# A change to a kernel

A Trainium2 kernel in raw Bass. Each change is traced through the code before it is run; then its result is given, and at the end why.

## The inputs

From the reference program:

~~~python
D_MODEL = 1024
BATCH = 1
SEQ = 256
DEPTH = 2
N_MIXERS = 2
N_SSD = (DEPTH + 1) // 2
N_FOX = DEPTH // 2
EPS = 1e-6
SSD_EXPAND = 2
SSD_D_INNER = SSD_EXPAND * D_MODEL
SSD_HEAD_DIM = 64
SSD_HEADS = SSD_D_INNER // SSD_HEAD_DIM
SSD_GROUPS = 4
SSD_HPG = SSD_HEADS // SSD_GROUPS
SSD_STATE = 128
SSD_CONV = 4
SSD_CHUNK = 128
SSD_CONV_DIM = SSD_D_INNER + 2 * SSD_GROUPS * SSD_STATE
SSD_IN_DIM = SSD_D_INNER + SSD_CONV_DIM + SSD_HEADS
FOX_HEAD_DIM = 64
FOX_HEADS = D_MODEL // FOX_HEAD_DIM
FOX_D = FOX_HEADS * FOX_HEAD_DIM
FOX_IN_DIM = 4 * FOX_D + FOX_HEADS
Q_BLOCK = 128
D_FF = 2816
FFN_CONV = 3
DEPTH_2 = 1
N_META = 16
BLOCK = 128
MLA_HEADS = 8
QK_NOPE = 64
QK_ROPE = 32
V_HEAD = 64
Q_LORA = 256
KV_LORA = 128
ROPE_THETA = 10000.0
MLA_WIDTH = MLA_HEADS * V_HEAD
CONV_CH = 512
CONV_K = 31
CONV_WIDTH = CONV_CH
MIX_WIDTH = MLA_WIDTH + CONV_WIDTH
IN_COLS = 2 * CONV_CH + Q_LORA + KV_LORA + QK_ROPE
N_KEYS = 128
N_EXPERTS = N_KEYS * N_KEYS
PEER_HEADS = 8
def setup_inputs(seed=0):
    out = dict(first_inputs(seed))
    for name, value in second_inputs(seed + 1).items():
        if name != "x":
            out[name + "_2"] = value
    return out
def setup_inputs(seed=0):
    import zlib
    import numpy as np
    out = dict(_drawn_inputs(seed))
    spreads = {}
    factors = {'mix_norm_g': 3.358,
     'ffn_norm_g': 4.5,
     'ssd_conv_b': 3.243,
     'ssd_norm_g': 4.706,
     'fox_q_norm_g': 8.0,
     'fox_k_norm_g': 8.0,
     'ffn_conv_b': 6.569,
     'g_mix_norm_2': 3.02,
     'g_q_2': 5.916,
     'g_kv_2': 3.88,
     'conv_b_2': 3.1,
     'g_conv_ln_2': 13.636,
     'b_conv_ln_2': 13.439,
     'g_out_attn_2': 16.05,
     'g_out_conv_2': 16.586,
     'g_ffn_norm_2': 32.053,
     'g_final_2': 7.969}
    for name, (base, spread) in spreads.items():
        noise = np.random.default_rng([zlib.crc32(name.encode()), seed]).standard_normal(out[name].shape)
        drawn = base * np.exp(spread * noise) if base else spread * noise
        out[name] = __import__('jax').numpy.asarray(drawn.astype(out[name].dtype))
    for name, factor in factors.items():
        out[name] = (out[name] * factor).astype(out[name].dtype)
    return out
~~~

## The kernel

This version passes the check below. Parts that the changes do not touch are left out, as marked.

~~~python
import math
import numpy as np
import concourse.bass as bass
from concourse import mybir
F32 = mybir.dt.float32
F32R = mybir.dt.float32r
BF16 = mybir.dt.bfloat16
U32 = mybir.dt.uint32
I32 = mybir.dt.int32
ACT = mybir.ActivationFunctionType
ALU = mybir.AluOpType
AX = mybir.AxisListType
P = 128
# ... lines 14 to 21 left out
INNER = 2048
GROUPS = 4
STATE = 128
HEADS = 32
HPG = 8
HD = 64
# ... lines 28 to 95 left out
def build(nc, A, out):
# ... lines 97 to 159 left out
    xdt = sb("xdt", [P, NT, INNER])
    dec = [sb("dec0", [P, HPG, P]), sb("dec1", [P, HPG, P], at=xn_at + 8192)]
    xdst = sb("xdst", [P, HPG, HD], at=xn_at + 12288)
# ... lines 163 to 172 left out
    dtv = sb("dtv", [P, 12, NT, HEADS], at=xn_at)
# ... lines 174 to 181 left out
    DA = HD + 2
# ... lines 183 to 203 left out
    mv = sb("mv", [P, 3, MH, HD])
# ... lines 205 to 261 left out
    ps = nc.alloc_psum_tensor("ps", [P, 8, 512], F32)
# ... lines 263 to 280 left out
    def bc(ap, axis, shape):
        return ap.unsqueeze(axis).broadcast_to(shape)
# ... lines 283 to 288 left out
    def sig_a(ins, s):
        signal("a", ins, s)
    def sig_v(ins, s):
        signal("v", ins, s)
# ... lines 293 to 348 left out
    def act_split(act, q, k, g, src, xh_):
        for c in (2 * q, 2 * q + 1):
            ins = nc.scalar.activation(xh_[:, c, :], src(c), ACT.Copy, scale=cols[:, g + c:g + c + 1] if isinstance(g, int) else g[:, c:c + 1])
# ... lines 352 to 358 left out
    def act_norm(act, k, g, pending, xh_=None):
# ... lines 360 to 370 left out
        for q in range(4):
            nc.scalar.activation(h[:, 2 * q:2 * q + 2, :].rearrange("p a b -> p (a b)"), ps[:, 4 + q, :], ACT.Copy).then_inc(h_kept, 1)
# ... lines 373 to 432 left out
    def chain_mark(v, s):
        sig_v(v.memset(stat[:, 127:128], 0.0), s)
    def pe_out(pe, src, nv, u0, done0):
        def fill(n):
            pe.wait_ge(y_ready, 1 if n == 0 else max(3, n // 2 + 1))
# ... lines 438 to 451 left out
    def out_split(v, n, gain, u0, done0, bank=2):
# ... lines 453 to 456 left out
        if gain is None:
            chain_v(v.tensor_copy(oh[:, n % 2], src))
            sig_v(v.tensor_tensor(ol[:, n % 2], src, oh[:, n % 2].bitcast(F32), ALU.subtract), o_ready)
        else:
# ... lines 461 to 466 left out
            sig_v(ins, o_ready)
# ... lines 468 to 472 left out
    def split_hi(act, u, slot, rnd):
        act.wait_ge(raw_in[slot], 16 * rnd)
        act.wait_ge(unit_used, u - 2)
        nc.scalar.activation(hi[slot][:], raw[slot][:], ACT.Copy).then_inc(hi_done, 1)
# ... lines 477 to 484 left out
    cb_mm, xdt_made, row_mm, dec_ready, m_ready, y_mm, yoff_mm = (
        sem(n) for n in ("cb_mm", "xdt_made", "row_mm", "dec_ready", "m_ready", "y_mm", "yoff_mm"))
    xdst_ready, st_mm, st_ready, z_evac, y_added, gated, g_ssq, y_ready = (
        sem(n) for n in ("xdst_ready", "st_mm", "st_ready", "z_evac", "y_added", "gated", "g_ssq", "y_ready"))
# ... lines 489 to 648 left out
    def _(pe):
# ... lines 650 to 657 left out
        def cumsum():
            pe.wait_ge(da_ready, 1)
            for c in range(NT):
                pe.matmul(ps[:, 5, c * HEADS:(c + 1) * HEADS], tri[:], dtv[:, 1, c, :], start=True, stop=True)
            pe.matmul(ps[:, 5, 2 * HEADS:3 * HEADS], ones[:], dtv[:, 1, 0, :], start=True, stop=True)
            for c in range(NT):
                for part in range(3):
                    m = pe.matmul(ps[part * HEADS:(part + 1) * HEADS, 5, (c + 1) * P:(c + 2) * P], dtv[:, 1, c, :], tri[:],
                                  start=True, stop=True)
            m.then_inc(acs_mm, 1)
        def xs_turn(v):
            pe.wait_ge(xbc_silu, 4 + v + 1)
            pe.wait_ge(xs_evac, max(v, 1))
            if v >= 2:
                pe.wait_ge(xdt_made, v - 1)
# ... lines 673 to 690 left out
                    pe_squares(pe, 0, True, True)
                m = three(pe, ps[:, 0, SEQ:2 * SEQ], wh[:, k, P:2 * P], wl[:, k, P:2 * P], xc[:, k, :], xcl[:, k, :],
                          k == 0, k == KC - 1)
            m.then_inc(unit_used, 1)
        def ssd():
            pe.wait_ge(consts, 1)
            for u in range(12):
                if u == 0:
                    first_unit()
                else:
                    unit_wait(pe, u)
                    if u >= 2:
                        pe.wait_ge(xbc_conv, u - 1)
                    pe_a(pe, u % RING, [ps[:, u % 2, 0:SEQ], ps[:, u % 2, SEQ:2 * SEQ]])
                if u == 1:
                    dt_rows()
                if u == 5:
                    cumsum()
                if u == 3:
                    pe.wait_ge(xbc_silu, 2)
                    for g in range(GROUPS):
                        m = pe.transpose(ps[:, 2, g * P:(g + 1) * P], bct[:, g, 0:P], ident[:])
                    m.then_inc(bt_filled, 1)
                if u >= 5:
                    xs_turn(u - 5)
            def z_unit(n):
                unit_wait(pe, U_Z + n)
                if n < 2:
                    pe.wait_ge(xbc_conv, 11 + n)
                else:
                    pe.wait_ge(z_evac, n - 1)
                pe_b(pe, (U_Z + n) % RING, [(ps[:, n % 2, t * 256:(t + 1) * 256], t * P, P) for t in range(NT)])
            def rowbc(i):
                g, c = CORE[i]
                pe.wait_ge(acs_ready, 1)
                if i >= 1:
                    pe.wait_ge(dec_ready, i)
                for q in range(2):
                    pe.matmul(ps[:, 4 + q, :], negm[:, T2 - P:], bc(identb[:], 1, [P, 4, P]), start=True, stop=False)
                    for r in range(4 * q, 4 * q + 4):
                        hd = g * HPG + r
                        m = pe.matmul(ps[:, 4 + q, (r % 4) * P:(r % 4 + 1) * P], head_at[0:3 * HEADS, hd:hd + 1].broadcast_to([3 * HEADS, P]),
                                      sum_rows[0:3 * HEADS, c * P:(c + 1) * P], start=False, stop=r % 4 == 3)
                m.then_inc(row_mm, 1)
            def y_diag(i):
                pe.wait_ge(m_ready, i + 1)
                if i >= 1:
                    pe.wait_ge(y_added, i)
                g, c = CORE[i]
                for r in range(HPG):
                    hd = g * HPG + r
                    m = pe.matmul(ps[:, 6, r * HD:(r + 1) * HD], dec[i % 2][:, r, :], xdt[:, c, hd * HD:(hd + 1) * HD], start=True, stop=True)
                m.then_inc(y_mm, 1)
                if c == 1:
                    pe.wait_ge(st_ready, g + 1)
                    pe.matmul(ps[:, 7, :], bct[:, GROUPS + g, P:2 * P], st_t[:], start=True, stop=True).then_inc(yoff_mm, 1)
            def cb(g):
                for c in range(NT):
                    m = pe.matmul(ps[:, 2, c * P:(c + 1) * P], bct[:, g, c * P:(c + 1) * P],
                                  bct[:, GROUPS + g, c * P:(c + 1) * P], start=True, stop=True)
                m.then_inc(cb_mm, 1)
            z_unit(0)
            xs_turn(7)
            for i, (g, c) in enumerate(CORE):
                rowbc(i)
                if i >= 1:
                    y_diag(i - 1)
                if i == 0:
                    pe.wait_ge(xs_evac, 8)
                    pe.wait_ge(xdt_made, 7)
                if c == 0:
                    cb(g)
                if i < 7:
                    z_unit(i + 1)
                if i == 0:
# ... lines 766 to 771 stand in the diff
                    pe.matmul(ps[:, 3, :], b_tm[:, g, :], xdst[:].rearrange("p a b -> p (a b)"),
                              start=True, stop=True).then_inc(st_mm, 1)
            y_diag(7)
            pe_out(pe, y_tm, 8, U_SOUT, 0)
        def ffn(l, u0):
            b = l * FT
            k = 1 + 2 * l
            def up(j, u, par, slot):
                pe.wait_ge(hi_done, u + 1)
                pe.wait_ge(lo_done, u + 1)
                if not isinstance(j, int) or j >= 2:
                    pe.wait_ge(f_read, j + (b - 1))
                first = isinstance(j, int) and j == 0
                pe_a(pe, slot, [ps[:, par, 0:SEQ], ps[:, par, SEQ:2 * SEQ]], ready=4 * k if first else None,
                     middle=(lambda: pe_squares(pe, k, True, False)) if first else None)
            def down(n, half, u, slot, first_k, last_k):
                pe.wait_ge(hi_done, u + 1)
                pe.wait_ge(lo_done, u + 1)
                pe.wait_ge(f_hid, n * 2 + (b + 2))
                pair = slice(2 * half, 2 * half + 2)
                if first_k:
                    pe.wait_ge(h_kept, 4 * k)
                pe_w(pe, slot, hdh[:, pair], hdl[:, pair], first_k, last_k)
            def turn(i, half, first_k):
                up(i * 2, i * 3 + (u0 - 1), 0, (u0 + 2) % RING)
                up(i * 2 + 1, i * 3 + u0, 1, u0 % RING)
                down(i - 1, 1 - half, i * 3 + (u0 + 1), (u0 + 1) % RING, first_k, False)
            up(0, u0, 0, u0 % RING)
            up(1, u0 + 1, 1, (u0 + 1) % RING)
            turn(1, 1, True)
            turn(2, 0, False)
            with nc.tensor.Fori(1, FT // 4) as q:
                turn(q * 2 + 1, 1, False)
                turn(q * 2 + 2, 0, False)
            down(FT // 2 - 1, 0, u0 + FFN_UNITS - 1, (u0 + FFN_UNITS - 1) % RING, False, True)
        def fox():
            H = FH
            def turn(n):
                if n >= 2:
                    pe.wait_ge(t_evac, n - 1)
                b = (5, 0)[n % 2]
                for t in range(NT):
                    pe.transpose(ps[0:DA, b, t * P:(t + 1) * P], fq[:, t, n, :], ident[:])
                for t in range(NT):
                    m = pe.transpose(ps[0:DA, b, (2 + t) * P:(3 + t) * P], fk[:, t, n, :], ident[:])
                m.then_inc(t_filled, 1)
            def scores(n):
                pe.wait_ge(t_evac, n + 1)
                if n >= 2:
                    pe.wait_ge(s_exp, n - 1)
                b = 2 + n % 2
                qt = qkt[n % 2][:].rearrange("p a b -> p (a b)")
                k0, n0, n1 = SEQ, P, 2 * P
                pe.matmul(ps[:, b, 0:n0], qt[0:DA, 0:P], qt[0:DA, k0:k0 + n0], start=True, stop=False)
                pe.matmul(ps[:, b, 0:n0], identb[:], negm[:, T2 - n0:], start=False, stop=True)
                pe.matmul(ps[:, b, n0:n0 + n1], qt[0:DA, P:2 * P], qt[0:DA, k0:k0 + n1], start=True, stop=False)
                pe.matmul(ps[:, b, n0:n0 + n1], identb[:], negm[:, T2 - n1:], start=False, stop=True).then_inc(s_mm, 1)
            def turn_p(n):
                pe.wait_ge(s_exp, n + 1)
                if n >= 1:
                    pe.wait_ge(pt_evac, n)
                for i in range(3):
                    m = pe.transpose(ps[:, 4, i * P:(i + 1) * P], pr[n % 2][:, i, :], ident[:])
                m.then_inc(pt_filled, 1)
            def values(n):
                pe.wait_ge(pt_evac, n + 1)
                b = 6 + (n // 4) % 2
                if n % 4 == 0 and n >= 8:
                    pe.wait_ge(o_evac, n // 4 - 1)
                r = n % 4
                o = [ps[:, b, (t * 4 + r) * HD:(t * 4 + r + 1) * HD] for t in range(NT)]
                pt = prt[n % 2]
                val = lambda t: fv[:, t, n * HD:(n + 1) * HD]
                pe.matmul(o[0], pt[:, 0, :], val(0), start=True, stop=True)
                pe.matmul(o[1], pt[:, 1, :], val(0), start=True, stop=False)
# ... lines 847 to 912 left out
        def mla():
# ... lines 914 to 1021 left out
            def values(n):
                pe.wait_ge(mpt_evac, n + 1)
                r = n % 4
                o = [ps[:, 6 + n // 4, (t * 4 + r) * HD:(t * 4 + r + 1) * HD] for t in range(NT)]
# ... lines 1026 to 1077 left out
        def routing():
# ... lines 1079 to 1087 left out
            for n in range(NT * PH // 2):
# ... lines 1089 to 1091 left out
                for r in range(2):
                    hd = 2 * q + r
                    m = pe.matmul(ps[:, 2 + n % 2, r * 256:(r + 1) * 256], qp[:, hd, t * P:(t + 1) * P], keys[:, hd, :],
# ... lines 1095 to 1187 left out
    def _(act):
# ... lines 1189 to 1193 left out
        act.wait_ge(pool_c, 3)
        s.activation(dtv[:, 8, 0, 0:1], ones[:, 0:1], ACT.Copy)
        act.wait_ge(gain_loaded, 16)
        for q in range(4):
            act.wait_ge(x_loaded[q], 16)
            act_split(act, q, 0, COLS["mix0"], lambda c: h[:, c, :], xc[:])
        for u in range(RING):
            act.wait_ge(raw_in[u], 16)
            s.activation(hi[u][:], raw[u][:], ACT.Copy).then_inc(hi_done, 1)
            if u < 2:
                for q in (2 * u, 2 * u + 1):
                    act_square(act, q, 0, h[:, 2 * q:2 * q + 2, :].rearrange("p a b -> p (a b)"))
        def softplus_neg(e, l, src, ready, n, e_sem, l_sem):
            act.wait_ge(ready, n)
            sig_a(s.activation(e, src, ACT.Exp, scale=-1.0), e_sem)
            act.wait_ge(e_sem, 1)
            sig_a(s.activation(l, e, ACT.Ln, bias=1.0), l_sem)
        def ssd():
            def xs_out(v):
                act.wait_ge(xs_filled, v + 1)
                sig_a(s.activation(x_tm[:, :, v * 256:(v + 1) * 256],
                             ps[:, 2 + v % 2, :].rearrange("p (a b) -> p a b", a=2), ACT.Copy), xs_evac)
            for u in range(12):
                if u == 3:
                    softplus_neg(dtv[:, 2], dtv[:, 3], dtv[:, 4], dt_abs, 1, dt_e, dt_ln)
                    act.wait_ge(rows_loaded, 16)
                    sig_a(s.activation(dtv[:, 5, 0, :], rows[:, ROWS["alog"]:ROWS["alog"] + HEADS], ACT.Exp), da_exp)
                if u == 7:
                    act.wait_ge(acs_ready, 1)
                    s.activation(dtv[:, 8, 0, :], dtv[:, 7, 0, :], ACT.Exp)
                    sig_a(s.activation(dtv[:, 9], dtv[:, 6], ACT.Exp), acs_e)
                act.wait_ge(xbc_conv, u + 1)
                if u < 4:
                    dst = bct[:, 2 * u:2 * u + 2, :]
                else:
                    v = u - 4
                    if v >= 2:
                        act.wait_ge(xs_filled, v - 1)
                    dst = xsf[v % 2][:]
                sig_a(s.activation(dst, cv[u % 2][:], ACT.Silu), xbc_silu)
                act_after(act, u)
                if u == 4:
                    act.wait_ge(bt_filled, 1)
                    sig_a(s.activation(b_tm[:].rearrange("p a b -> p (a b)"), ps[:, 2, :], ACT.Copy), xs_evac)
                if u >= 5:
                    xs_out(u - 5)
            xs_out(7)
            def z_out(n):
                g = n // 2
                act.wait_ge(unit_used, U_Z + n + 1)
                if n % 2 == 1 and g >= 1:
                    act.wait_ge(gated, 2 * g)
                if n % 2 == 0 and g >= 2:
                    act.wait_ge(gated, 2 * g - 2)
                src = ps[:, n % 2, :].rearrange("p (a b) -> p a b", a=2)
                if n == 0:
                    act.wait_ge(rc_ready, 1)
                for t in range(NT):
                    dst = sz[t][:, 256:512] if n % 2 else first_half(g, t)
                    ins = s.activation(dst, src[:, t, :], ACT.Silu, scale=rc[:, t:t + 1])
                sig_a(ins, z_evac)
                act_after(act, U_Z + n)
            def squares(i):
                g, c = CORE[i]
                act.wait_ge(gated, i + 1)
                sig_a(s.activation(xdst_sq[:], y_tm[:, c, g * 512:(g + 1) * 512], ACT.Square,
                             accum_out=stat[:, 16 + i:17 + i]), g_ssq)
            def exps(i):
                g, c = CORE[i]
                act.wait_ge(row_mm, i + 1)
                if i >= 2:
                    act.wait_ge(y_mm, i - 1)
                for r in range(HPG):
                    hd = g * HPG + r
# ... lines 1268 to 1276 stand in the diff
                sig_a(s.activation(st_t[:], ps[:, 3, :], ACT.Copy), st_ready)
                if g >= 1:
                    squares(2 * g - 2)
                    squares(2 * g - 1)
                exps(2 * g + 1)
                z_out(2 * g + 1)
                if g < GROUPS - 1:
                    z_out(2 * g + 2)
            squares(6)
            squares(7)
            for n in range(7):
                act.wait_ge(unit_used, U_SOUT + n + 1)
                act_after(act, U_SOUT + n)
        xdst_sq = cbm_sq
        def ffn(l, u0):
            act_norm(act, 1 + 2 * l, COLS[f"ffn{l}"], (U_SOUT + 7, U_FOUT + 3)[l])
            b = l * FT
            def silu(j):
                act.wait_ge(f_conv, j + (b + 1))
                s.activation(fcv[:], fcv[:], ACT.Silu).then_inc(f_silu, 1)
            def after(u, slot, rnd):
                act.wait_ge(raw_in[slot], rnd * 16)
                act.wait_ge(unit_used, u - (RING - 1))
                s.activation(hi[slot][:], raw[slot][:], ACT.Copy).then_inc(hi_done, 1)
            silu(0)
            act_after(act, u0)
            silu(1)
            act_after(act, u0 + 1)
            with nc.scalar.Fori(1, FT // 2) as i:
                silu(i * 2)
                n = u0 + 2
                after(i * 3 + n, n % RING, i + (n // RING + 1))
                silu(i * 2 + 1)
                n = u0 + 3
                after(i * 3 + n, n % RING, i + (n // RING + 1))
                n = u0 + 4
                after(i * 3 + n, n % RING, i + (n // RING + 1))
        def fox():
            act.wait_ge(r_add, 5)
            act.dma_start(wf[:], A["w_f"]).then_inc(wf_loaded, 16)
            act_norm(act, 2, COLS["mix1"], U_FFN0 + FFN_UNITS - 1)
            act.dma_start(hm[:], A["meta_t"]).then_inc(meta_loaded, 16)
            def turned(n):
                act.wait_ge(t_filled, n + 1)
                if n >= 2:
                    act.wait_ge(s_mm, n - 1)
                b = (5, 0)[n % 2]
                s.activation(qkt[n % 2][0:DA, 0:2].rearrange("p a b -> p (a b)"), ps[0:DA, b, 0:SEQ], ACT.Copy, scale=gqk[0:DA, 0:1])
                sig_a(s.activation(qkt[n % 2][0:DA, 2:4].rearrange("p a b -> p (a b)"), ps[0:DA, b, SEQ:2 * SEQ], ACT.Copy), t_evac)
            def exps(n):
                act.wait_ge(s_max, n + 1)
                b = 2 + n % 2
                pm, n0, n1 = pr[n % 2][:].rearrange("p a b -> p (a b)"), P, 2 * P
                if n >= 2:
                    act.wait_ge(pt_filled, n - 1)
                st = stat[:, 32:32 + 96]
                mx, sm = st[:, 2 * (n % 4):2 * (n % 4) + 2], st[:, 16 + 2 * n:16 + 2 * n + 2]
                s.activation(pm[:, 0:n0], ps[:, b, 0:n0], ACT.Exp, bias=mx[:, 0:1], accum_out=sm[:, 0:1])
                sig_a(s.activation(pm[:, n0:n0 + n1], ps[:, b, n0:n0 + n1], ACT.Exp, bias=mx[:, 1:2],
                             accum_out=sm[:, 1:2]), s_exp)
            for n in range(16):
                if n == 15:
                    turned(0)
                    turned(1)
                act.wait_ge(unit_used, U_FQ + n + 1)
                if n == 0:
                    act.wait_ge(rc_ready, 2)
                src = ps[:, n % 2, :].rearrange("p (a b) -> p a b", a=2)
                part = n % 4
                sl = slice(part * 256, (part + 1) * 256)
                if 4 <= n < 12:
                    q = n - 4
                    if q >= 2:
                        act.wait_ge(b_sq, q - 1)
                    for t in range(NT):
                        ins = s.activation(ps[:, 2 + q % 2, t * 256:(t + 1) * 256], src[:, t, :], ACT.Square, scale=rc[:, t:t + 1])
                    sig_a(ins, q_squares)
                else:
                    dst, fn = (fg, ACT.Sigmoid) if n < 4 else (fv, ACT.Copy)
                    for t in range(NT):
                        ins = s.activation(dst[:, t, sl], src[:, t, :], fn, scale=rc[:, t:t + 1])
                    sig_a(ins, b_evac)
# ... lines 1359 to 1361 left out
            for n in range(FH):
# ... lines 1363 to 1365 left out
                for k in range(2 * n, min(2 * n + 2, CONV_K)):
                    c = COLS["cconv"] + k
                    ins = s.activation(diag[:, k, :], ident[:], ACT.Copy, scale=cols[:, c:c + 1])
# ... lines 1369 to 1372 left out
        def mla():
# ... lines 1374 to 1382 left out
            s.activation(xh[:, :, 0:META], xmh[:], ACT.Copy)
            s.activation(xl[:, :, 0:META], xml[:], ACT.Copy)
            act_after(act, U_FFN1 + FFN_UNITS - 1)
            for q in range(4):
                s.activation(h[:, 2 * q:2 * q + 2, :].rearrange("p a b -> p (a b)"), ps[:, 4 + q, :], ACT.Copy).then_inc(h_kept, 1)
# ... lines 1388 to 1391 left out
            s.activation(dgm[0:META, :], ident[0:META, 0:META], ACT.Copy, scale=rc[0:META, 2:3])
            for q, r in enumerate((0, 1, 3, 4)):
                ins = s.activation(tmp[0][:, q * P:(q + 1) * P], ident[:], ACT.Copy, scale=rc[:, r:r + 1])
            sig_a(ins, row_diag)
            act.wait_ge(unit_used, U_CQ + 1)
            act_after(act, U_CQ)
            for t in range(NT):
                sig_a(s.activation(tmp[3][:, 0:256], ps[:, 0, t * 256:(t + 1) * 256], ACT.Square, scale=rc[:, t:t + 1],
# ... lines 1400 to 1403 left out
            for i in range(3):
                m_ = META if i == 0 else P
                r = rc[0:META, 2:3] if i == 0 else rc[:, i - 1:i]
                sig_a(s.activation(tmp[3][0:m_, 256:256 + P], ps[0:m_, 1, i * 160:i * 160 + P], ACT.Square, scale=r,
                             accum_out=mst[0:m_, (44, 42, 43)[i]:(45, 43, 44)[i]]), lat_ssq)
                act.wait_ge(lat_ssq, 3 + i)
            def conv_gate(n):
# ... lines 1411 to 1413 left out
                sig_a(s.activation(tmp[3][:, 0:T2], ps[:, 5 + 2 * (n % 2), 0:T2], ACT.Sigmoid), c_sig)
# ... lines 1415 to 1417 left out
            for t in range(NT):
                act.wait_ge(uq_mm, t + 1)
                for n in range(2):
                    ins = s.activation(mq[:, t, 4 * n:4 * n + 4, :], ps[:, t * 2 + n, 0:384].rearrange("p (a b) -> p a b", a=4),
                                       ACT.Copy, scale=1.0 / math.sqrt(QD))
                sig_a(ins, uq_evac)
            conv_gate(3)
            for i in range(3):
                m_ = META if i == 0 else P
                if i == 2:
                    act.wait_ge(mkt_filled, 1)
                    sig_a(s.activation(mkt[0:QD].rearrange("p a b -> p (a b)"), ps[0:QD, 0, 0:MH * META], ACT.Copy), mkt_evac)
                act.wait_ge(ukv_mm, i + 1)
                b0 = 4 + 2 * (i % 2)
                for n in range(2):
                    src = ps[0:m_, b0 + n, :].rearrange("p (a b) -> p a b", a=4)
                    s.activation(mk[0:m_, i, 4 * n:4 * n + 4, 0:NOPE], src[:, :, 0:NOPE], ACT.Copy)
                    s.activation(mv[0:m_, i, 4 * n:4 * n + 4, :], src[:, :, NOPE:128], ACT.Copy)
                sig_a(s.activation(mk[0:m_, i, :, NOPE:QD], bc(kr[0:m_, i, :], 1, [m_, MH, ROPE]), ACT.Copy), ukv_evac)
            h0 = FH
            def turned(n):
# ... lines 1439 to 1441 left out
                sig_a(s.activation(mqt[n % 2][0:QD].rearrange("p a b -> p (a b)"), ps[0:QD, 0, :], ACT.Copy), t_evac)
            def exps(n):
# ... lines 1444 to 1449 left out
                sig_a(s.activation(pm[:, n0:n0 + n1], ps[:, b, n0:n0 + n1], ACT.Exp, bias=mx[:, 1:2],
                             accum_out=sm[:, 1:2]), s_exp)
            def p_turned(n):
# ... lines 1453 to 1455 left out
                s.activation(mpt[n % 2][:, 0:3, :].rearrange("p a b -> p (a b)"), ps[:, 4, 0:384], ACT.Copy)
                sig_a(s.activation(mpt[n % 2][0:META, 3:5, :].rearrange("p a b -> p (a b)"), ps[0:META, 5, 0:256], ACT.Copy), mpt_evac)
# ... lines 1458 to 1464 left out
            def squares(half, done):
# ... lines 1466 to 1468 left out
                sig_a(s.activation(stat[:, 8:9], mst[:, 48:49], ACT.Copy), done)
            def highs(n):
# ... lines 1471 to 1473 left out
                for kk in range(2):
                    g = COLS["gout"] + 2 * n + kk
                    ins = s.activation(oh[:, n % 2, kk], ps[:, 2 + n % 2, kk * SEQ:(kk + 1) * SEQ], ACT.Copy, scale=cols[:, g:g + 1])
# ... lines 1477 to 1483 left out
            for t in range(NT):
                act.wait_ge(ln_ready, t + 1)
                sig_a(s.activation(mix[:, t, 512:1024], ps[:, t, :], ACT.Silu), ln_silu)
# ... lines 1487 to 1494 left out
        def expert_split(m, s, f, rnd, used):
# ... lines 1496 to 1499 left out
            nc.scalar.activation(hi[s][:, q], raw[s][:, q], ACT.Copy).then_inc(e_hi_done, 1)
        def routing():
# ... lines 1502 to 1505 left out
            for n in range(4):
                act.wait_ge(unit_used, U_WQ + n + 1)
                sig_a(s.activation(qp[:, 2 * n:2 * n + 2, :].rearrange("p a b -> p (a b)"), ps[:, n % 2, :], ACT.Copy), wq_evac)
                act_after(act, U_WQ + n)
                if n == 1:
                    for q in range(4):
                        act.wait_ge(x_scaled, q + 1)
                        for c in (2 * q, 2 * q + 1):
                            ins = s.activation(xc[:, c, :], new_h(c), ACT.Copy)
# ... lines 1515 to 1519 left out
            for n in range(NT * PH // 2):
                t, q = n // 4, n % 4
                act.wait_ge(sc_mm, n + 1)
                sig_a(s.activation(sc[:, t, 4 * q:4 * q + 4, :].rearrange("p a b -> p (a b)"), ps[:, 2 + n % 2, :], ACT.Copy,
                                   scale=rc[:, t:t + 1]), sc_evac)
            for q in range(4):
                act.wait_ge(ht_filled, q + 1)
                sig_a(s.activation(xn[:, q // 2, (q % 2) * 512:(q % 2 + 1) * 512], ps[:, 4 + q, :], ACT.Copy), ht_evac)
            act.dma_start(h_save, xn[:].rearrange("p a b -> p (a b)")).then_inc(h_saved, 16)
        def experts():
# ... lines 1530 to 1535 left out
            def take_gates(n, b):
                act.wait_ge(g_mm, n + 1)
                nc.scalar.activation(gates[:, :, bass.ds(n * GT, GT)],
                                     ps[:, 4 + b, :].rearrange("p (t j) -> p j t", t=GT), ACT.Copy).then_inc(g_evac, 1)
# ... lines 1540 to 1559 left out
            sig_a(s.activation(tv[:], tv[:], ACT.Exp), tv_exp)
# ... lines 1561 to 1578 left out
            sig_a(s.activation(stat[:, 8:9], stat[:, 0:1], ACT.Copy), fin_act)
            act.wait_ge(fin_dve, 1)
            s.activation(fo[:, 0, :], fo[:, 0, :], ACT.Copy, scale=stat[:, 4:5]).then_inc(fin_act, 1)
# ... lines 1582 to 1589 left out
    def _(v):
# ... lines 1591 to 1601 left out
        def ssd():
# ... lines 1603 to 1610 left out
            sig_v(v.tensor_tensor(wdtl[:], wdt[:], wdth[:].bitcast(F32), ALU.subtract), dt_split)
# ... lines 1612 to 1614 left out
            def dt_first():
                v.wait_ge(dt_mm, 1)
                v.wait_ge(rows_loaded, 16)
                for t in range(NT):
                    ins = v.scalar_tensor_tensor(dtv[:, 10, t, :], ps[:, 4, t * HEADS:(t + 1) * HEADS], rc[:, t:t + 1], RH("dtb", HEADS), ALU.mult, ALU.add)
                ch(ins)
                ch(v.tensor_scalar(dtv[:, 11], dtv[:, 10], -1.0, None, ALU.mult))
                sig_v(v.tensor_tensor(dtv[:, 4], dtv[:, 10], dtv[:, 11], ALU.max), dt_abs)
            def dt_finish():
                v.wait_ge(dt_ln, 1)
                log1p_parts(dtv[:, 2], dtv[:, 3], dtv[:, 4], dtv[:, 11])
                ch(v.scalar_tensor_tensor(dtv[:, 0], dtv[:, 10], 0.0, dtv[:, 3], ALU.max, ALU.add))
                v.wait_ge(da_exp, 1)
                ch(v.scalar_tensor_tensor(dtv[:, 1], dtv[:, 0], -1.0, bc(dtv[:, 5, 0, :], 1, [P, NT, HEADS]), ALU.mult, ALU.mult))
                chain_mark(v, da_ready)
            def acs():
                v.wait_ge(acs_mm, 1)
                ch(v.tensor_copy(dtv[:, 6], ps[:, 5, 0:64].rearrange("p (a b) -> p a b", a=2)))
                ch(v.tensor_tensor(dtv[:, 7, 0, :], ps[:, 5, 64:96], dtv[:, 6, 0, :], ALU.subtract))
                ch(v.tensor_scalar(dtv[:, 10], dtv[:, 6], -1.0, None, ALU.mult))
# ... lines 1635 to 1642 left out
                ch(v.tensor_copy(sum_rows[second], sum_rest[second]))
                ch(v.tensor_copy(sum_rows[third], sum_rest[third]))
                ch(v.tensor_tensor(sum_rest[third], sum_rest[third], sum_rows[third], ALU.subtract))
                ch(v.tensor_copy(sum_rows[third], sum_rest[third]))
                chain_mark(v, acs_ready)
            def make_xdt(n):
                v.wait_ge(xs_evac, n + 2)
                sig_v(v.tensor_tensor(xdt[:, :, n * 256:(n + 1) * 256].rearrange("p t (a b) -> p t a b", a=4),
                                      ps[:, 2 + n % 2, :].rearrange("p (t a b) -> p t a b", t=2, a=4),
                                      dtv[:, 0, :, 4 * n:4 * n + 4].unsqueeze(3).broadcast_to([P, NT, 4, HD]), ALU.mult), xdt_made)
            w0 = COLS["sconv"]
            for u in range(12):
                if u == 0:
                    v.wait_ge(cols_loaded, 16)
                if u == 2:
                    dt_first()
                if u == 4:
                    dt_finish()
                if u == 6:
                    acs()
                v.wait_ge(unit_used, u + 1)
                both = ps[:, u % 2, :].rearrange("p (a b) -> p a b", a=2)
                ch(v.tensor_tensor(both, both, bc(rrow[:, META:], 1, [P, 2, SEQ]), ALU.mult))
                if u >= 2:
                    v.wait_ge(xbc_silu, u - 1)
                tiles = [16 + 2 * u, 17 + 2 * u] if u < 4 else [2 * (u - 4), 2 * (u - 4) + 1]
                for f, tile in enumerate(tiles):
                    src, dst = ps[:, u % 2, f * SEQ:(f + 1) * SEQ], cv[u % 2][:, f, :]
                    w = lambda n: cols[:, w0 + 5 * tile + n:w0 + 5 * tile + n + 1]
                    ch(v.tensor_scalar(dst, src, w(3), w(4), ALU.mult, ALU.add))
                    for s_ in (1, 2, 3):
                        ins = v.scalar_tensor_tensor(dst[:, s_:SEQ], src[:, 0:SEQ - s_], w(3 - s_), dst[:, s_:SEQ], ALU.mult, ALU.add)
                        if s_ < 3 or f == 0:
                            ch(ins)
                sig_v(ins, xbc_conv)
                if u >= 6:
                    make_xdt(u - 6)
            v.wait_ge(acs_e, 1)
            make_xdt(6)
            make_xdt(7)
            def scale_group(g, bank):
                v.wait_ge(g_ssq, 2 * g + 2)
                r = stat[:, 24 + 2 * g:26 + 2 * g]
                rsqrt(v, ch, r, stat[:, 16 + 2 * g:18 + 2 * g], 512, rs[:, 0, 0:2], ps[:, bank, 0:2], rs[:, 2, 0:2])
                for c in range(NT):
                    yg = y_tm[:, c, g * 512:(g + 1) * 512]
                    ins = v.tensor_scalar(yg, yg, r[:, c:c + 1], None, ALU.mult)
                sig_v(ins, y_ready)
            hsl = lambda g: slice(g * HPG, (g + 1) * HPG)
            def add_y(i):
                g, c = CORE[i]
                yg = y_tm[:, c, g * 512:(g + 1) * 512]
                v.wait_ge(y_mm, i + 1)
                ch(v.tensor_tensor(yg, yg, ps[:, 6, :], ALU.add))
                if c == 1:
                    v.wait_ge(yoff_mm, g + 1)
                    ch(v.tensor_tensor(tmp[1][:].rearrange("p (a b) -> p a b", a=HPG), ps[:, 7, :].rearrange("p (a b) -> p a b", a=HPG),
                                       bc(dtv[:, 9, 1, hsl(g)], 2, [P, HPG, HD]), ALU.mult))
                    ch(v.tensor_tensor(yg, yg, tmp[1][:], ALU.add))
                chain_mark(v, y_added)
            def gate_group(g):
                v.wait_ge(z_evac, 2 * g + 2)
                for c in range(NT):
                    yg = y_tm[:, c, g * 512:(g + 1) * 512]
                    if g % 2 == 0:
                        sig_v(v.tensor_tensor(yg, yg, sz[c][:], ALU.mult), gated)
                    else:
                        ch(v.tensor_tensor(yg[:, 0:256], yg[:, 0:256], first_half(g, c), ALU.mult))
                        sig_v(v.tensor_tensor(yg[:, 256:512], yg[:, 256:512], sz[c][:, 256:512], ALU.mult), gated)
            def gate_and_scale(n):
                if n == 2:
                    add_y(2 * GROUPS - 1)
                    gate_group(GROUPS - 1)
                if n == 3:
# ... lines 1717 to 1727 stand in the diff
                    add_y(i - 1)
                v.wait_ge(dec_ready, i + 1)
                v.wait_ge(cb_mm, g + 1)
                sig_v(v.tensor_tensor(dec[i % 2][:], dec[i % 2][:], bc(ps[:, 2, c * P:(c + 1) * P], 1, [P, HPG, P]), ALU.mult), m_ready)
                if g >= 1 and c == 0:
                    gate_group(g - 1)
                if g >= 1 and c == 1:
                    v.wait_ge(st_ready, g + 1)
                    scale_group(g - 1, 3)
            dve_out(v, 8, COLS["snorm"], U_SOUT, 0, gate_and_scale)
        def ffn(l, u0):
            k_ = 1 + 2 * l
            dve_norm(v, k_, COLS[f"ffn{l}"], (U_SOUT + 8, U_FOUT + 4)[l])
            dve_acc(v, k_)
            dve_rows(v, k_)
            b = l * FT
            w0 = COLS[f"fconv{l}"]
            def tile(j, par, half, used):
                src, val = ps[:, par, 0:SEQ], ps[:, par, SEQ:2 * SEQ]
                hid = ps[:, 2 + par, 0:SEQ]
                w = lambda n: cols[:, bass.ds(j * 4 + (w0 + n), 1)]
                k = (j + b) * 4
                at = 2 * half + par
                both = ps[:, par, :].rearrange("p (a b) -> p a b", a=2)
                v.wait_ge(unit_used, used)
                v.tensor_tensor(both, both, bc(rrow[:, META:], 1, [P, 2, SEQ]), ALU.mult).then_inc(f_chain, 1)
                v.wait_ge(f_chain, k + 1)
                v.tensor_scalar(fcv[:], src, w(2), w(3), ALU.mult, ALU.add).then_inc(f_chain, 1)
                v.wait_ge(f_chain, k + 2)
                v.scalar_tensor_tensor(fcv[:, 1:SEQ], src[:, 0:SEQ - 1], w(1), fcv[:, 1:SEQ], ALU.mult, ALU.add).then_inc(f_chain, 1)
                v.wait_ge(f_chain, k + 3)
                v.scalar_tensor_tensor(fcv[:, 2:SEQ], src[:, 0:SEQ - 2], w(0), fcv[:, 2:SEQ], ALU.mult, ALU.add).then_inc(f_conv, 1)
                v.wait_ge(f_silu, j + (b + 1))
                v.tensor_tensor(hid, fcv[:], val, ALU.mult).then_inc(f_read, 1)
                v.wait_ge(f_read, j + (b + 1))
                v.tensor_copy(hdh[:, at, :], hid).then_inc(f_chain, 1)
                v.wait_ge(f_chain, k + 4)
                v.tensor_tensor(hdl[:, at, :], hid, hdh[:, at, :].bitcast(F32), ALU.subtract).then_inc(f_hid, 1)
            tile(0, 0, 0, u0 + 1)
            tile(1, 1, 0, u0 + 2)
            with nc.vector.Fori(0, FT // 4) as q:
                for half in (1, 0):
                    n = 2 - half
                    tile(q * 4 + 2 * n, 0, half, q * 6 + (u0 + 3 * n))
                    tile(q * 4 + 2 * n + 1, 1, half, q * 6 + (u0 + 3 * n + 1))
        def meta_split():
            g1, g2 = COLS["final"], COLS["mix2"]
            ch(v.tensor_tensor(gmix[:], cols[:, g1:g1 + KC], cols[:, g2:g2 + KC], ALU.mult))
            ch(v.memset(w2[:, :, 0], 1.0))
            ch(v.tensor_tensor(w2[:, :, 1], cols[:, g1:g1 + KC], cols[:, g1:g1 + KC], ALU.mult))
            v.wait_ge(meta_loaded, 16)
            ch(v.tensor_tensor(hmt[:], hm[:], hm[:], ALU.mult))
            ch(v.tensor_reduce(hms[:], hmt[:].rearrange("p a b -> p b a"), AX.X, ALU.add))
            ch(v.tensor_tensor(hmt[:], hm[:], bc(cols[:, g2:g2 + KC], 2, [P, KC, META]), ALU.mult))
            ch(v.tensor_copy(xmh[:], hmt[:]))
            ch(v.tensor_tensor(xml[:], hmt[:], xmh[:].bitcast(F32), ALU.subtract))
        def fox():
            H = FH
            st = stat[:, 32:128]
            dve_norm(v, 2, COLS["mix1"], U_FFN0 + FFN_UNITS)
            dve_acc(v, 2)
            v.wait_ge(wf_loaded, 16)
            ch(v.tensor_copy(wfh[:], wf[:]))
            sig_v(v.tensor_tensor(wfl[:], wf[:], wfh[:].bitcast(F32), ALU.subtract), wf_split)
            dve_cols(v, 2)
            gc = COLS["fqk"]
            ch(v.memset(gqk[:], 1.0))
            ch(v.scalar_tensor_tensor(gqk[0:HD], cols[0:HD, gc:gc + 1], HD ** -0.5, cols[0:HD, gc + 1:gc + 2], ALU.mult, ALU.mult))
            ch(v.memset(fq[:, :, :, HD], 1.0))
            ch(v.memset(fk[:, :, :, HD + 1], 1.0))
            pair = lambda c: ps[:, 6, c:c + 2 * FH].rearrange("p (a b) -> p a b", a=2)
            v.wait_ge(h_kept, 8)
            v.wait_ge(f_mm, 1)
            for t in range(NT):
# ... lines 1802 to 1804 left out
            sig_v(v.scalar_tensor_tensor(fst[:, 5], pair(32), -1.0, fst[:, 0], ALU.mult, ALU.max), f_abs)
# ... lines 1806 to 1817 left out
            for q in range(8):
# ... lines 1819 to 1822 left out
                sig_v(v.tensor_reduce(eight(0), ps[:, 2 + q % 2, :].rearrange("p (t a b) -> p t a b", t=2, a=4), AX.X, ALU.add), b_sq)
                ch(v.tensor_scalar(rs[:, 0, 0:8], ps[:, 4, 0:8], 1.0 / HD, EPS, ALU.mult, ALU.add))
                rsqrt(v, ch, ps[:, 4, 32:40], None, HD, rs[:, 0, 0:8], ps[:, 4, 16:24], rs[:, 1, 0:8])
                ch(v.tensor_tensor(r8, eight(32), bc(rc[:, 0:NT], 2, [P, NT, 4]), ALU.mult))
                sig_v(v.tensor_tensor(dst[:, :, 4 * part:4 * part + 4, 0:HD], ps[:, q % 2, :].rearrange("p (t a b) -> p t a b", t=2, a=4),
                                      r8.unsqueeze(3).broadcast_to([P, NT, 4, HD]), ALU.mult), qk_norm)
                if q == 3:
                    v.wait_ge(cum_mm, 1)
                    cum = ps[:, 5, 0:2 * FH].rearrange("p (a b) -> p a b", a=2)
                    ch(v.tensor_copy(fq[:, :, :, HD + 1], cum))
                    ch(v.tensor_scalar(fk[:, :, :, HD], cum, -1.0, None, ALU.mult))
            def maxes(n):
# ... lines 1835 to 1840 left out
                sig_v(v.tensor_reduce(mx[:, 1:2], ps[:, b, n0:n0 + n1], AX.X, ALU.max, negate=True), s_max)
            def turned(n):
# ... lines 1843 to 1845 left out
                sig_v(v.tensor_copy(prt[n % 2][:].rearrange("p a b -> p (a b)"), ps[:, 4, 0:384]), pt_evac)
            def outs(q):
# ... lines 1848 to 1851 left out
                for t in range(NT):
                    o = xn[:, t, q * 256:(q + 1) * 256]
                    ins = v.tensor_tensor(o.rearrange("p (a b) -> p a b", a=4), ps[:, b, t * 256:(t + 1) * 256].rearrange("p (a b) -> p a b", a=4),
                                          sm.rearrange("p (a b) -> p b a", b=2)[:, t, :].unsqueeze(2).broadcast_to([P, 4, HD]), ALU.mult)
                sig_v(ins, o_evac)
# ... lines 1857 to 1859 left out
                sig_v(ins, o_gated)
# ... lines 1861 to 1874 left out
        def mla():
# ... lines 1876 to 1922 left out
            def conv_gate(n):
# ... lines 1924 to 1926 left out
                sig_v(v.tensor_tensor(two, two, bc(rrow[:], 1, [P, 2, T2]), ALU.mult), c_scaled)
                v.wait_ge(c_sig, n + 1)
                sig_v(v.tensor_tensor(hc[:, n, HCW - T2:], tmp[3][:, 0:T2], ps[:, b, 0:T2], ALU.mult), c_read)
            conv_gate(0)
            conv_gate(1)
            def rotate(x1, x2, scale, cosv, sinv, t1, t3, o1, o2):
                ch(v.scalar_tensor_tensor(t1, x2, scale, sinv, ALU.mult, ALU.mult))
                ch(v.scalar_tensor_tensor(t3, x1, scale, sinv, ALU.mult, ALU.mult))
                ch(v.scalar_tensor_tensor(x1, x1, scale, cosv, ALU.mult, ALU.mult))
                ch(v.scalar_tensor_tensor(x2, x2, scale, cosv, ALU.mult, ALU.mult))
# ... lines 1937 to 1948 left out
            ch(v.tensor_tensor(cqt[:], ps[:, 2, :].rearrange("p (a b) -> p a b", a=2), bc(cols[:, g0:g0 + 2], 2, [P, 2, SEQ]), ALU.mult))
# ... lines 1950 to 1957 left out
            for t in range(NT):
# ... lines 1959 to 1962 left out
                cosv, sinv = (bc(ps[:, 0, 384 + (2 + 2 * t + q) * 16:384 + (3 + 2 * t + q) * 16], 1, [P, MH, 16]) for q in range(2))
# ... lines 1964 to 1973 left out
            def maxes(n):
# ... lines 1975 to 1980 left out
                sig_v(v.tensor_reduce(mx[:, 1:2], ps[:, b, n0:n0 + n1], AX.X, ALU.max, negate=True), s_max)
            def outs(q):
# ... lines 1983 to 1985 left out
                for t in range(NT):
                    o = mix[:, t, q * 256:(q + 1) * 256]
                    ins = v.tensor_tensor(o.rearrange("p (a b) -> p a b", a=4), ps[:, 6 + q, t * 256:(t + 1) * 256].rearrange("p (a b) -> p a b", a=4),
                                          sm.rearrange("p (a b) -> p b a", b=2)[:, t, :].unsqueeze(2).broadcast_to([P, 4, HD]), ALU.mult)
# ... lines 1990 to 2011 left out
            sig_v(ins, mix_a)
# ... lines 2013 to 2016 left out
            def lows(n):
# ... lines 2018 to 2022 left out
                sig_v(ins, o_ready)
# ... lines 2024 to 2035 left out
            for t in range(NT):
                m = ps[:, t, :]
                ch(v.scalar_tensor_tensor(m, m, ag[:, t, 0:1], RH("lng", 512), ALU.subtract, ALU.mult))
                sig_v(v.scalar_tensor_tensor(m, m, r[:, t:t + 1], RH("lnb", 512), ALU.mult, ALU.add), ln_ready)
# ... lines 2040 to 2046 left out
            sig_v(ins, mix_c)
            lows(2)
            lows(3)
        def routing():
# ... lines 2051 to 2100 left out
            sig_v(v.tensor_tensor(tvf, tvf, bc(stat[:, 16:32], 2, [P, NT * PH, TOPK]), ALU.subtract), tv_sub)
# ... lines 2102 to 2108 left out
            ch(v.tensor_tensor(tvf, tvf, bc(stat[:, 16:32], 2, [P, NT * PH, TOPK]), ALU.mult))
# ... lines 2110 to 2187 left out
def kernel(**inputs):
# ... lines 2189 to 2217 left out
    cols = np.concatenate(
        [chunks(a["mix_norm_g"][0]), chunks(a["ffn_norm_g"][0]), chunks(a["mix_norm_g"][1]), chunks(a["ffn_norm_g"][1]),
# ... lines 2220 to 2224 left out
         chunks(a["final_norm_g"]), np.concatenate([qk_gain, np.zeros((P - HD, 2), qk_gain.dtype)], axis=0)], axis=1)
# ... lines 2226 to 2249 left out
~~~

## The check

Each version is built for the chip and then run in the instruction-level simulator with its race detector on. The run must end, and the outputs must be finite and agree with the reference within bounds. A version can fail by a data race, a semaphore race, a deadlock, NaN or inf, wrong values, a read of memory that it has not written, or a refusal by the build. The simulator fills memory that was never written with NaN and refuses most reads of bytes that still belong to an earlier tile.

## Change 1, to the kernel above

~~~diff
--- before.py
+++ after.py
@@ -766,6 +766,8 @@
                     pe.wait_ge(xs_evac, 9)
                     pe.wait_ge(xdt_made, 8)
                 if c == 0:
+                    if g >= 2:
+                        pe.wait_ge(y_ready, g - 1)
                     pe.wait_ge(xdst_ready, g + 1)
                     if g >= 1:
                         pe.wait_ge(st_ready, g)
@@ -1268,9 +1270,21 @@
                     ins = s.activation(dec[i % 2][:, r, :], ps[:, 4 + r // 4, (r % 4) * P:(r % 4 + 1) * P], ACT.Exp,
                                        bias=dtv[:, 10, c, hd:hd + 1])
                 sig_a(ins, dec_ready)
+            def state_input(g):
+                act.wait_ge(xdt_made, 2 * g + 2)
+                if g >= 1:
+                    act.wait_ge(st_mm, g)
+                for r in range(HPG):
+                    hd = g * HPG + r
+                    ins = s.activation(xdst[:, r, :], xdt[:, 0, hd * HD:(hd + 1) * HD], ACT.Copy, scale=dtv[:, 8, 0, hd:hd + 1])
+                sig_a(ins, xdst_ready)
             z_out(0)
             for g in range(GROUPS):
+                if g == 0:
+                    state_input(0)
                 exps(2 * g)
+                if g >= 1:
+                    state_input(g)
                 act.wait_ge(st_mm, g + 1)
                 if g >= 1:
                     act.wait_ge(yoff_mm, g)
@@ -1717,11 +1731,6 @@
                     scale_group(GROUPS - 1, 0)
             for i, (g, c) in enumerate(CORE):
                 xg = x_tm[:, c, g * 512:(g + 1) * 512].rearrange("p (a b) -> p a b", a=HPG)
-                if c == 0:
-                    if g >= 1:
-                        v.wait_ge(st_mm, g)
-                    sig_v(v.tensor_tensor(xdst[:], xdt[:, c, g * 512:(g + 1) * 512].rearrange("p (a b) -> p a b", a=HPG),
-                                          bc(dtv[:, 8, 0, hsl(g)], 2, [P, HPG, HD]), ALU.mult), xdst_ready)
                 yv = y_tm[:, c, g * 512:(g + 1) * 512].rearrange("p (a b) -> p a b", a=HPG)
                 ch(v.tensor_tensor(yv, xg, bc(RH("dskip", HEADS)[:, hsl(g)], 2, [P, HPG, HD]), ALU.mult))
                 if i >= 1:
~~~

### Trace

1. The diff, in order.
 - PE core loop, c == 0, g >= 2: adds `pe.wait_ge(y_ready, g - 1)` before the state matmul into PSUM bank 3.
 - ACT: adds `state_input(g)`, which waits on `xdt_made` and `st_mm`, reads `xdt` and `dtv[:, 8, 0]`, writes `xdst` and raises `xdst_ready`. It is called before `exps(0)` for g = 0, and after `exps(2 * g)` for g = 1 to 3.
 - DVE: removes the multiply that made `xdst`, its `st_mm` wait and its `xdst_ready` increment.

2. Values. The old block multiplied `xdt[:, 0, g*512:(g+1)*512]` by `dtv[:, 8, 0, hsl(g)]`, broadcast over 64 columns. The new loop takes r = 0..7 with hd = 8g + r. For g = 2 that is hd 16 to 23, columns 1024 to 1535, each slice scaled by its own [P, 1] column. `xdst[:, r, :]` is [P, 64], as is the source. All eight slices are written, and `sig_a(ins, xdst_ready)` rides on the last. The product is the same.

3. Legality. ACT reads and writes SBUF with a per-partition scale, a form `act_split` already uses, and the operands have matching shapes. The Trainium skill's ScalarE page says copy is filler in every table set, so no set conflict arises. ACT also writes other matmul operands of the default `sb` type, such as `dec` in `exps`, so an ACT producer for a matmul input is not new in kind.

4. Is `xdt` complete when ACT reads it? `make_xdt(n)` writes columns n*256 to n*256+255 for both chunks and increments `xdt_made`. Group g needs n = 2g and 2g+1, a count of 2g + 2. The added wait is `act.wait_ge(xdt_made, 2 * g + 2)`: 2, 4, 6, 8. DVE makes all eight before its core loop. The last needs `xs_evac` 9, which `xs_out(7)` gives on ACT before `z_out(0)`. This closes without a cycle.

5. Is `dtv[:, 8, 0]` safe to read on ACT? It is written on ACT at u == 7 by `s.activation(dtv[:, 8, 0, :], dtv[:, 7, 0, :], ACT.Exp)`, with no increment of its own. `acs_e` rides on the next activation, and `state_input` does not wait on `acs_e`. `xdt_made` >= 2 does not help, because DVE waits on `acs_e` only before `make_xdt(6)`. The Trainium skill's VectorE page warns that a same-engine scale operand can be read stale without a semaphore, so the read needs a wait that covers the Exp. `xs_out(7)` makes ACT wait for `xs_filled` 8. The PE turn that fills that bank, `xs_turn(7)`, first waits `xbc_silu` >= 12, the increment of ACT's u = 11 Silu, which stands after the Exp on a strict-FIFO engine. The `xs_filled` increment itself is in left-out lines, but the same wait guards the printed bank read. The round trip ACT to PE to ACT precedes `state_input(0)`, so the Exp has finished. The early one-element write into `dtv[:, 8, 0, 0:1]` is older still.

6. Is `xdst` overwritten while PE reads it? For g >= 1 ACT waits `st_mm` >= g, raised by the matmul that reads the previous `xdst`. The matmul for g waits `xdst_ready` >= g + 1. Only ACT now increments `xdst_ready`: 1, 2, 3, 4.

7. Could an earlier tenant of bytes xn_at+12288 to 14335 still be live at `state_input(0)`? The lines naming other tenants are left out. By then ACT has waited `xbc_conv` 12, `xs_filled` 8 and `unit_used` U_Z + 1, so DVE's convolutions and PE's input units and turns are behind it. DVE can still have only the last `make_xdt` calls and the printed start of its core loop, whose targets are `xdt` and `y_tm`. `dec[1]` ends at xn_at+12288, exactly where `xdst` starts, and `dtv` takes 12*2*32*4 = 3072 bytes from xn_at. No printed overlap remains.

8. Bank 3. `scale_group(g - 1, 3)` on DVE uses `ps[:, 3, 0:2]` as rsqrt scratch. Formerly the DVE-made `xdst` held back the next state matmul until that scratch was done; moving it to ACT drops that order. Does the added wait replace it? The scratch users are `scale_group(0)` at i = 3, `scale_group(1)` at i = 5 and `scale_group(2)` at i = 7. They raise `y_ready` to 1, 2, 3 on their last instruction. State matmul g = 2 (i = 4) must follow `scale_group(0)` and waits for 1; g = 3 (i = 6) must follow `scale_group(1)` and waits for 2. Matmul g = 1 has no scratch before it. In the other direction, DVE waits `st_ready` >= g + 1 before scratching, so both the matmul and ACT's copy out of bank 3 are over. ACT's next read waits on the next matmul. At i = 0 PE still waits `xs_evac` 9 and `xdt_made` 8 before bank 3's first use. Every bank 3 pair is ordered.

9. Does the new PE wait make a cycle? Take g = 2, PE at i = 4. `scale_group(0)` at DVE i = 3 needs `dec_ready` 4 (`exps(3)`, ACT iteration 1), `cb_mm` 2, `y_mm` 3 (`y_diag(2)`, PE i = 3), `st_ready` 2 and `g_ssq` 2 (`squares(0)`, `squares(1)`, ACT iteration 1). `gated` for those squares comes from DVE i = 2. All precede PE's blocked instruction. ACT, in iteration 2, does `exps(4)` from `rowbc(4)`, already issued, then `state_input(2)` needing `st_mm` 2, then waits `st_mm` 3. For g = 3 the same shift gives `scale_group(1)` at DVE i = 5, fed by ACT iteration 2 and PE i = 5. At g = 0, `state_input(0)` needs nothing from PE's core beyond what `z_out(0)` and `xs_out(7)` used. No cycle.

10. What went with DVE's `v.wait_ge(st_mm, g)`? At i = 2g DVE has already passed `add_y(2g - 2)`, which needs `y_mm` 2g - 1. PE issues that `y_diag` at i = 2g - 1, after state matmul g - 1, and the Trainium skill's TensorE page says matmuls complete in program order. The removed wait was therefore implied. The removed block's neighbour, the `yv` multiply, reads `x_tm`, guarded by `xs_evac` 9 in `make_xdt(7)`, and keeps its own `ch`.

11. Semaphore use: the `y_ready` waits 1 and 2 come before `pe_out`'s waits on the same engine, and the printed increments come only from DVE's `scale_group`.

12. Weighing. No fault was found. The riskiest new access is ACT's read of `dtv[:, 8, 0]` with no direct wait in `state_input`; it is closed by `act.wait_ge(xs_filled, v + 1)` at v = 7 through `pe.wait_ge(xbc_silu, 4 + v + 1)`. Next is bank 3, closed by the new `y_ready` wait with the exact count. The forecast is a pass, with the left-out aliases as the residual doubt.

Verdict before the run: it passes the check (chance of passing: 90 in 100).

### Result

The version passed the check. It also gave the right result on a Trainium2 chip.

## Why change 1 passed

A near version failed with a data race:

~~~text
PsumBankConflict: PSUM bank conflict (core 0): PE WRITE(ps) and the earlier DVE READ(ps) both use PSUM bank 3, partitions 0-31, and nothing orders them: the earlier instruction is DVE instruction #209 and engine PE is only synchronized with DVE instructions through #198.
[cut]
~~~

From that version to this one:

~~~diff
--- before.py
+++ after.py
@@ -767,4 +767,6 @@
                     pe.wait_ge(xdt_made, 8)
                 if c == 0:
+                    if g >= 2:
+                        pe.wait_ge(y_ready, g - 1)
                     pe.wait_ge(xdst_ready, g + 1)
                     if g >= 1:
~~~

The riskiest place is PSUM bank 3. DVE's `scale_group(g - 1, 3)` uses `ps[:, 3, 0:2]` as rsqrt scratch, and PE's state matmul writes all of `ps[:, 3, :]`. While DVE made `xdst`, PE's wait on `xdst_ready` also placed that matmul after the earlier DVE scratch, since DVE runs in order. With ACT raising `xdst_ready`, that order is gone. The added `pe.wait_ge(y_ready, g - 1)` restores it: `scale_group(0)` raises `y_ready` to 1 before the matmul for g = 2, and `scale_group(1)` raises it to 2 before that for g = 3.

The near version differs only in lacking those two lines. Its message names a PE write and an earlier DVE read of `ps`, bank 3, with PE synchronized with DVE only through #198 while the read is #209. The pair is likely the g = 2 state matmul against the scratch read of `scale_group(0)`; the message names no source line.

The deciding rule, from the message and the PSUM skill page, is that two engines touching one bank and quadrant must be ordered. The new wait closes no cycle, because `scale_group(g - 2)` needs only PE work issued before it.

The trace in hindsight. Step 8 decided it: it found the order lost with the DVE producer and checked the `y_ready` counts 1 and 2. Step 5 infers from left-out lines that `xs_filled` rises after the turn's `xbc_silu` wait, and step 7 leaves unprinted tenants of the `xdst` bytes open. The simulator pass settles both for the checker; the chip run gave the right result but does not prove an order on every schedule.

To carry over. When a producer moves to another engine, list every PSUM bank that its old semaphore ordered only through that engine's program order, and check that a wait with the exact count replaces it.
